# A change to a kernel

A Trainium2 kernel in raw Bass. Each change is traced through the code before it is run; then its result is given, and at the end why.

## The inputs

From the reference program:

~~~python
D_MODEL = 2048
BATCH = 1
SEQ = 256
DEPTH = 1
CHUNK = 64
D_MIX = D_MODEL
D_LRU = D_MIX // 2
N_LRU_HEADS = 8
LRU_HEAD_DIM = D_LRU // N_LRU_HEADS
D_SC = D_MIX - D_LRU
N_SC_GROUPS = 16
SC_GROUP_DIM = D_SC // N_SC_GROUPS
LRU_CONV_W = 4
SC_CONV_W = 3
RG_C = 8.0
D_FF = 5632
EPS = 1e-6
D_IN = 2 * D_LRU + 3 * D_SC
kernel_name = "hybrid_rglru_shortconv_macaron_block"
_drawn_inputs = setup_inputs
def setup_inputs(seed: int = 0) -> dict:
    key = jax.random.key(seed)
    ks = jax.random.split(key, 32)
    f32 = jnp.float32
    def nrm(k, shape, fan_in):
        return jax.random.normal(k, shape, f32) * (fan_in ** -0.5)
    def gain(k, shape):
        return 1.0 + 0.05 * jax.random.normal(k, shape, f32)
    L = DEPTH
    u = jax.random.uniform(ks[20], (L, D_LRU), f32, 0.9, 0.999)
    a0 = u ** (1.0 / RG_C)
    lam = jnp.log(a0) - jnp.log1p(-a0)
    return {
        "x": jax.random.normal(ks[0], (BATCH, SEQ, D_MODEL), f32),
        "ffn1_pre_g": gain(ks[1], (L, D_MODEL)),
        "ffn1_w_gate": nrm(ks[2], (L, D_MODEL, D_FF), D_MODEL),
        "ffn1_w_up": nrm(ks[3], (L, D_MODEL, D_FF), D_MODEL),
        "ffn1_w_down": nrm(ks[4], (L, D_FF, D_MODEL), D_FF),
        "ffn1_post_g": gain(ks[5], (L, D_MODEL)),
        "mix_pre_g": gain(ks[6], (L, D_MODEL)),
        "w_in": nrm(ks[7], (L, D_MODEL, D_IN), D_MODEL),
        "lru_conv_w": nrm(ks[8], (L, LRU_CONV_W, D_LRU), LRU_CONV_W),
        "lru_conv_b": 0.01 * jax.random.normal(ks[9], (L, D_LRU), f32),
        "lru_w_r": nrm(ks[10], (L, N_LRU_HEADS, LRU_HEAD_DIM, LRU_HEAD_DIM), LRU_HEAD_DIM),
        "lru_b_r": 0.01 * jax.random.normal(ks[11], (L, N_LRU_HEADS, LRU_HEAD_DIM), f32),
        "lru_w_i": nrm(ks[12], (L, N_LRU_HEADS, LRU_HEAD_DIM, LRU_HEAD_DIM), LRU_HEAD_DIM),
        "lru_b_i": 0.01 * jax.random.normal(ks[13], (L, N_LRU_HEADS, LRU_HEAD_DIM), f32),
        "lru_lambda": lam,
        "sc_conv_w": nrm(ks[14], (L, SC_CONV_W, D_SC), SC_CONV_W),
        "w_out": nrm(ks[15], (L, D_MIX, D_MODEL), D_MIX),
        "mix_post_g": gain(ks[16], (L, D_MODEL)),
        "ffn2_pre_g": gain(ks[17], (L, D_MODEL)),
        "ffn2_w_gate": nrm(ks[18], (L, D_MODEL, D_FF), D_MODEL),
        "ffn2_w_up": nrm(ks[19], (L, D_MODEL, D_FF), D_MODEL),
        "ffn2_w_down": nrm(ks[21], (L, D_FF, D_MODEL), D_FF),
        "ffn2_post_g": gain(ks[22], (L, D_MODEL)),
    }
def setup_inputs(seed=0):
    import zlib
    import numpy as np
    out = dict(_drawn_inputs(seed))
    spreads = {}
    factors = {'lru_conv_b': 3.309, 'lru_b_r': 64.0, 'lru_b_i': 52.549, 'ffn2_post_g': 3.577}
    for name, (base, spread) in spreads.items():
        noise = np.random.default_rng([zlib.crc32(name.encode()), seed]).standard_normal(out[name].shape)
        drawn = base * np.exp(spread * noise) if base else spread * noise
        out[name] = __import__('jax').numpy.asarray(drawn.astype(out[name].dtype))
    for name, factor in factors.items():
        out[name] = (out[name] * factor).astype(out[name].dtype)
    return out
~~~

## The kernel

This version passes the check below. Parts that the changes do not touch are left out, as marked.

~~~python
import concourse.bass as bass
from concourse import mybir
from contextlib import ExitStack
P = 128
TOK = 2
W = 512
GK = 2
SLOTS = 4
EPS = 1e-6
def hybrid_block_kernel(nc, x, f1_pre, f1_wg, f1_wu, f1_wd, f1_post, mix_pre, w_in, conv_w, conv_b,
                        w_r, b_r, w_i, b_i, lam, sc_w, w_out, mix_post, f2_pre, f2_wg, f2_wu, f2_wd,
                        f2_post, out):
    f32, f32r = mybir.dt.float32, mybir.dt.float32r
    ALU, ACT, AX = mybir.AluOpType, mybir.ActivationFunctionType, mybir.AxisListType
    ds = bass.ds
    D, F = f1_wg.shape[1], f1_wg.shape[2]
# ... lines 17 to 20 left out
    T = TOK * P
    KD, KF = D // P, F // P
    MC = W // P
    NC = D // W
    FC = F // W
    JC = DL // W
    GP, GF = KD // GK, KF // GK
# ... lines 28 to 36 left out
    before, uses, last_use, count = [], [], [None] * SLOTS, [0] * SLOTS
# ... lines 38 to 42 left out
    class Place:
        def __init__(self, g0, it=0, stride=0):
            self.g0, self.it, self.stride = g0, it, stride
        def slot(self, j):
            return slots[self.g0 + j]
        def count(self, j):
            return self.it * self.stride + (self.g0 + j + 1)
        def first(self, j):
            return before[self.g0 + j] is None
        def freed(self, j):
            return self.it * self.stride + (before[self.g0 + j] + 1)
        def loaded(self, j):
            g = self.g0 + j
            per = 16 * (uses[g + self.stride] - uses[g]) if self.stride else 0
            return self.it * per + 16 * uses[g]
# ... lines 58 to 71 stand in the diff
    FORM[0, "D2"] = n_forms
# ... lines 73 to 82 stand in the diff
    for k in range(SLOTS, GF - 2, 2):
        KK += [k + 1, k]
    DS = tuple(g for g, k in enumerate(KK) if k % 2 == 0 and (SLOTS + 2 if g < GF else SLOTS) <= k < GF - 2)
    ND, NF_D = len(DS), (GF - 2 - SLOTS) // 2
    N1, N5, N6, N7, N2, N4, N3, N8 = range(8)
    S1, S2, S4, D1 = range(4)
# ... lines 89 to 95 stand in the diff
    w_in_v, w_out_v = rows(w_in), rows(w_out)
    x_v, out_v = rows(x), rows(out)
    keep = nc.dram_tensor("resid_keep", [P, TOK, D], f32, kind="Internal").ap()
    ctx = ExitStack()
    with ctx:
        def sb(name, shape, dt=f32):
            return ctx.enter_context(nc.sbuf_tensor(name, shape, dt))
        def sem(name):
            return ctx.enter_context(nc.semaphore(name))
        ring_at = (nc.sbuf_base + 31) // 32 * 32
        raw = sb("raw", [P, SLOTS, GK, W])
        w_hi = sb("w_hi", [P, SLOTS, GK, W], f32r)
# ... lines 108 to 129 left out
        first = (nc.sbuf_base + 31) // 32 * 32
# ... lines 131 to 143 left out
        xf32, _ = at("xf32", [P, n_forms, 2, P], 0)
        x32, _ = at("x32", [P, KD, T], o)
        tsum, _ = at("tsum", [P, 2, 3, W], o)
# ... lines 147 to 153 left out
        u_raw = [over(f"u_raw{n}", [P, 2, 4, W], f32, a) for n, a in enumerate((ring_at, resid_at))]
# ... lines 155 to 176 left out
        D_FORMS = (slice(0, NF_D - 1), slice(NF_D - 1, NF_D))
# ... lines 178 to 183 left out
        def unit(ring_of, p):
            return ring_of[p % 4 // 2][:, p % 2]
# ... lines 186 to 214 left out
        def part(t):
            return slice(t * P, t * P + P)
# ... lines 217 to 257 left out
        y_ready = sem("y_ready")
        y_hi = sem("y_hi")
        y_lo = sem("y_lo")
        stored = sem("stored")
        unit_raw = [sem(f"unit_raw{n}") for n in range(4)]
        pair_raw = [sem(f"pair_raw{n}") for n in range(2)]
        pair_sum = [sem(f"pair_sum{n}") for n in range(2)]
        pair_used = sem("pair_used")
        unit_hi, unit_lo = sem("unit_hi"), sem("unit_lo")
        unit_used = sem("unit_used")
        sums_done = sem("sums_done")
        t_hi_done, t_lo_done = sem("t_hi_done"), sem("t_lo_done")
# ... lines 270 to 276 left out
        form_sum, form_hi, form_lo = sem("form_sum"), sem("form_hi"), sem("form_lo")
# ... lines 278 to 287 left out
        rest_ready = sem("rest_ready")
        rest_added = sem("rest_added")
# ... lines 290 to 296 stand in the diff
        def pair_sem(f, g):
            return (ds_count(f, g) - 1) % 2
# ... lines 299 to 301 left out
            return NU * f + p + 1
        def ds_count(f, p):
# ... lines 304 to 322 stand in the diff
            3 * KD + HEADS * n for n in (0, TAPS_A, TAPS_A + 1, TAPS_A + 2, TAPS_A + 3, TAPS_A + 4))
        HI_FIRST = ("split:0 hi:0 split:1 hi:1 split:2 split:3 hi:2 hi:3 split:4 hi:4 split:5 hi:5 "
# ... lines 325 to 347 left out
        def _(sync):
# ... lines 349 to 353 left out
            def load_gain(g, first=0, end=D):
                sync.dma_start(gpost[:, first:end], g[:, first:end].broadcast_to([P, end - first])).then_inc(gpost_in, 16)
# ... lines 356 to 369 left out
            def ffn(f):
                up, down = starts[f"up{f + 1}"], starts[f"down{f + 1}"]
                w_gate, w_up, w_down = ffn_w[f]
                for j in range(GP):
                    load_chunk(Place(up), w_gate, 0, [j])
# ... lines 375 to 379 left out
                for j in range(GP):
                    load_chunk(Place(up + GP), w_up, 0, [j])
                    if f == 1 and j == 3:
# ... lines 383 to 391 stand in the diff
                        sync.wait_ge(unit_used, unit_count(f, (0, HALVES - 1), 4 + g))
                    else:
# ... lines 394 to 397 left out
                    k, b = GK * KK[g], d_raw[d_place(g)]
                    if g in DS:
                        sync.dma_start(b[:, B12], w_down[:, k + 1, first + W:first + 2 * W]
# ... lines 401 to 404 left out
                    else:
                        sync.dma_start(b.rearrange("p (k n) c -> p k (n c)", k=GK),
                                       w_down[:, k:k + GK, first:first + 2 * W]).then_inc(d_full[g % 4], 16)
# ... lines 408 to 421 left out
            def load_half(f, w, q):
                it, c = q
                for p in range(GP):
                    if q[1] == 0 and p < 4:
                        old = Place(starts[f"up{f + 1}"])
                        if p < 2:
                            sync.wait_ge(lo_ready, old.count(2 * GP - 3 + 2 * p))
                        elif p == 2:
                            sync.wait_ge(blk_sq, NBLK * (2 * f + 1))
                            if f:
                                sync.wait_ge(resid_kept, 16)
# ... lines 433 to 447 stand in the diff
                        sync.dma_start(raw_u[:, B21:B22 + 1].rearrange("p n c -> p (n c)"),
                                       w[:, GK * p, cols(0, 2)]).then_inc(unit_raw[p % 4], 16)
                        sync.dma_start(raw_u[:, B11], w[:, GK * p + 1, cols(0, 1)]).then_inc(unit_raw[p % 4], 16)
                    else:
                        sync.dma_start(raw_u.rearrange("p (k n) c -> p k (n c)", k=GK),
                                       w[:, GK * p:GK * p + GK, cols(0, 2)]).then_inc(unit_raw[p % 4], 16)
            X_LOADS = ((0, 1), (2,), (3,), (4, 5, 6, 7), (), (), (), ())
            ffn(0)
            for q, (kind, jc) in enumerate(Z):
# ... lines 457 to 473 left out
        def _(pool):
# ... lines 475 to 495 left out
            def forms(f):
                for k, (t, c) in enumerate(BLOCKS):
                    pool.wait_ge(blk_lo, NBLK * 2 * f + k + 1)
                    tiles = slice(MC * c, MC * c + MC)
                    pool.tensor_tensor(x32[:, tiles, part(t)], xT_hi[:, tiles, part(t)].bitcast(f32),
                                       xT_lo[:, tiles, part(t)].bitcast(f32), ALU.add).then_inc(x32_done, 1)
                pool.wait_ge(x32_done, NBLK * (f + 1))
                def form(name, p):
                    return xf32[:, FORM[p, name]:FORM_END:6, 1]
                def tile(p, k, t):
                    return x32[:, 2 * p + k:KD:4, part(t)]
                base = NF * f
                pool.tensor_tensor(form("D1", 0), tile(0, 1, 0), tile(0, 1, 1), ALU.subtract).then_inc(form_sum, 1)
                pool.tensor_tensor(xf32[:, FORM[0, "D2"], 1], x32[:, 0, part(0)], x32[:, 0, part(1)], ALU.subtract
                                   ).then_inc(form_sum, 1)
                pool.tensor_tensor(form("D1", 1), tile(1, 1, 0), tile(1, 1, 1), ALU.subtract).then_inc(form_sum, 1)
                pool.tensor_tensor(form("D2", 1), tile(1, 0, 0), tile(1, 0, 1), ALU.subtract).then_inc(form_sum, 1)
                pool.tensor_tensor(form("S1", 0), tile(0, 1, 1), tile(0, 0, 1), ALU.add).then_inc(form_sum, 1)
                pool.wait_ge(form_sum, base + 5)
# ... lines 515 to 529 stand in the diff
                    pool.wait_ge(d_b12[n], d_pairs(f, g))
                    pool.dma_start(d_raw[d_place(g)][:, B12], ffn_w[f][2][:, GK * KK[g] + 1, first:first + W],
                                   accum_op=ALU.add).then_inc(d_pair[n], 16)
# ... lines 533 to 549 left out
        def _(act):
# ... lines 551 to 590 left out
            def hand_over(r):
                pl = Place(starts[PHASE[r]])
                act.wait_ge(cst_ready, min(r, 1) + 1)
                for what, n in order(HI_FIRST if r == 0 else HI):
                    if what == "split":
                        split(pl, n)
                    elif what == "hi":
# ... lines 598 to 600 left out
            def hidden_copy(f, r, src, first, t):
                act.wait_ge(hid_xp, r)
                tiles = slice(first, first + MC) if isinstance(first, int) else ds(first, MC)
                sc.copy(hT32[:, tiles, part(t)], bank(src).rearrange("p (m q) -> p m q", q=P)).then_inc(hT_out, 1)
            def pair_copy(f, q, n, src=XB):
                t, k = n // 2, n % 2
                it, c = q
                i = c // 2 - 1
# ... lines 609 to 615 stand in the diff
                    act.wait_ge(form_sum, NF * f + n + 1)
                    sc.copy(xf[:, FORMS[n], 0], xf32[:, FORMS[n], 1]).then_inc(form_hi, 1)
            FORMS_AT = {GP + 5: (0, 1), GP + 6: (2,), GP + 7: (3,)}
            def first_chunks(f):
                pl = Place(starts[f"up{f + 1}"])
                for j in range(GP, 2 * GP):
# ... lines 622 to 627 left out
                    form_hi_of(f, *FORMS_AT.get(j, ()))
                half_hi(f, (0, 0), 0)
                form_hi_of(f, 4, 5, 6)
# ... lines 631 to 635 left out
            def half_hi(f, q, p):
                act.wait_ge(unit_raw[p % 4], raw_count(f, q, p))
# ... lines 638 to 651 stand in the diff
                act.wait_ge(bank_done, lin(q, 5, 5 * HALVES * f + 1))
                if c == 0:
                    act.wait_ge(hid_done, TOK * (f + 1))
                elif c % 2 == 0:
                    act.wait_ge(pair_hid, lin(q, 1, TOK * PAIRS * f))
                else:
                    act.wait_ge(hid_xp, lin(q, TOK, ROUNDS * f))
                sc.copy(product(q, 0), bank(M1)).then_inc(m1_out, 1)
            def half_copy(f, q, n):
                if q[1] == 0 and n < TOK:
                    hidden_copy(f, ROUNDS * f + n + 1, XB, 0, n)
                elif q[1] and q[1] % 2 == 0:
                    pair_copy(f, q, n)
            def gate_silu(f, q):
                if q[1] % 2:
                    act.wait_ge(evac, lin(q, EVAC, EVAC * HALVES * f))
# ... lines 668 to 670 left out
            def half_steps(f, q, last=False):
                after = (q[0], q[1] + 1)
# ... lines 673 to 681 stand in the diff
                half_copy(f, q, 1)
                sums_hi(f, q, 6)
                half_hi(f, q, 7)
                half_copy(f, q, 2)
                if last:
                    act.wait_ge(unit_used, unit_count(f, q, 2))
                    hidden_hi(f, 0)
                    hidden_hi(f, 1)
                    m1_copy(f, q)
                else:
                    half_hi(f, after, 0)
                    m1_copy(f, q)
                    sums_hi(f, after, 0)
                    half_hi(f, after, 1)
                half_copy(f, q, 3)
# ... lines 697 to 701 left out
            def summed_chunks(g0, n_groups, hook):
                with act.Fori(0, NC - 1) as it:
                    pl = Place(g0 + n_groups, it, n_groups)
                    for j in range(n_groups):
                        if j == hook:
                            act.wait_ge(w_used, pl.count(-1))
                            for t in range(TOK):
                                bank_square(it, t)
                        split(pl, j)
            def ffn(f):
                up, down = starts[f"up{f + 1}"], starts[f"down{f + 1}"]
# ... lines 713 to 721 stand in the diff
                act.wait_ge(unit_used, unit_count(f, (0, HALVES - 1), 6))
                hidden_hi(f, 2)
                down_hi(f, 2)
                act.wait_ge(unit_used, unit_count(f, (0, HALVES - 1), 7))
                hidden_hi(f, 3)
                down_hi(f, 3)
                for n in range(2 * TOK):
                    pair_copy(f, (0, HALVES), n, M5 + n)
# ... lines 730 to 816 left out
            def gates(jc, what, ms):
# ... lines 818 to 832 left out
                if what == "root":
                    act.wait_ge(tanh_done, MC * (jc + 1))
# ... lines 835 to 844 left out
            def mixer_steps(q, j):
# ... lines 846 to 853 left out
                if (q, j) in Y_PART:
                    n = Y_PART[q, j]
                    act.wait_ge(y_ready, n + 1)
                    sc.copy(hT_hi[:, MC * n:MC * n + MC, :], yy[:]).then_inc(y_hi, 1)
# ... lines 858 to 871 left out
        def _(dve):
# ... lines 873 to 895 left out
            def update(d, n, t, c):
# ... lines 897 to 902 left out
                ve.scalar_tensor_tensor(out=resid[:, t, columns(c)], in0=bank(2 * c + t),
                                        scalar=rstd[:, 0, t:t + 1], in1=resid[:, t, columns(c)],
                                        op0=ALU.mult, op1=ALU.add).then_inc(resid_new, 1)
# ... lines 906 to 932 left out
            def pre_norm(r):
# ... lines 934 to 936 left out
                ve.tensor_scalar(mean[:, 1, :], tot[:, 1, :], 1 / D, EPS, ALU.mult, ALU.add).then_inc(mean_pre, 1)
# ... lines 938 to 943 left out
            def pair_hidden(f, q, t):
                dve.wait_ge(act_ready, lin(q, 1, TOK * PAIRS * f + t))
                dve.wait_ge(evac, lin(q, EVAC, EVAC * (HALVES * f + 1)))
                ve.scalar_tensor_tensor(out=half(q)[t][:], in0=half(q)[t][:], scalar=rstd[:, 1, t:t + 1],
                                        in1=half((0, 0))[t][:], op0=ALU.mult, op1=ALU.mult).then_inc(pair_hid, 1)
            def hidden_lo(f, b):
                dve.wait_ge(hT_hi_done, FC * f + b + 1)
                if b >= 2:
                    dve.wait_ge(d_form, 8 * f + (8 if b >= FC - 2 else 4))
                tiles = slice(MC * b, MC * b + MC)
                ve.tensor_tensor(hT_lo[:, tiles], hT32[:, tiles], hT_hi[:, tiles].bitcast(f32), ALU.subtract
                                 ).then_inc(hT_lo_done, 1)
# ... lines 956 to 962 stand in the diff
            FORMS_AT = {GP + 5: (0, 1), GP + 6: (2,), GP + 7: (3,)}
            def first_chunks(f):
                pl = Place(starts[f"up{f + 1}"])
                for j in range(GP, 2 * GP):
# ... lines 967 to 970 left out
                    split(pl, j)
                    form_lo_of(f, *FORMS_AT.get(j, ()))
# ... lines 973 to 996 stand in the diff
                base, banks = EVAC * HALVES * f, 5 * HALVES * f
                for j in js:
                    if j == 0:
                        dve.wait_ge(m1_out, lin(q, 1, HALVES * f + 1))
                        dve.wait_ge(bank_done, lin(q, 5, banks + 2))
# ... lines 1002 to 1008 stand in the diff
                        ins = ve.tensor_tensor(e[0], bank(M2), e[0], ALU.add)
                    elif j == 3:
                        dve.wait_ge(evac, lin(q, EVAC, base + 2))
                        ins = ve.tensor_tensor(e[1], bank(M3), e[1], ALU.subtract)
                    elif j == 4:
                        dve.wait_ge(bank_done, lin(q, 5, banks + 5))
                        ins = ve.tensor_tensor(e[3], bank(M5), e[2], ALU.subtract)
                    elif j == 5:
                        dve.wait_ge(evac, lin(q, EVAC, base + 4))
                        ins = ve.tensor_tensor(e[1], bank(M5), e[1], ALU.add)
                    else:
                        dve.wait_ge(evac, lin(q, EVAC, base + 5))
                        dve.wait_ge(unit_used, unit_count(f, q, GP - 1))
                        ins = ve.tensor_tensor(e[2], bank(M4), e[2], ALU.add)
                    ins.then_inc(evac, 1)
            def half_steps(f, q):
                it, c = q
                prev, after = (it, c - 1), (it, c + 1)
                if c:
                    bank_sums(f, prev, range(EVAC))
                else:
                    hidden(f)
                half_lo(f, q, 1)
                half_sums(f, q, 2)
                if c and c % 2 == 0:
# ... lines 1034 to 1046 stand in the diff
                half_lo(f, q, 7)
                if c < HALVES - 1:
                    seven_first(f, after)
            def seven_first(f, q):
                half_sums(f, q, 0)
                half_lo(f, q, 0)
                sums_lo(f, q, 0)
            def summed_chunks(d, g0, n_groups, hook):
                with dve.Fori(0, NC - 1) as it:
                    for j in range(n_groups):
                        if j == hook:
                            for t in range(TOK):
                                gain_bank(d, it, t)
                        split(Place(g0 + n_groups, it, n_groups), j)
            def ffn(f):
# ... lines 1062 to 1064 left out
                half_lo(f, (0, 0), 0)
                form_lo_of(f, 4, 5, 6)
# ... lines 1067 to 1075 stand in the diff
                down_lo(f, 0)
                bank_sums(f, last, range(2))
# ... lines 1078 to 1133 left out
            def down_form(f, n, late=False):
                units = D_FORMS[late]
# ... lines 1136 to 1140 left out
                if n == S1:
                    if late:
                        dve.wait_ge(hT_out, ROUNDS * (f + 1))
                    else:
                        dve.wait_ge(unit_used, unit_count(f, (0, HALVES - 1), GP - 1))
# ... lines 1146 to 1161 left out
            def down_lo(f, p):
# ... lines 1163 to 1166 left out
                ve.tensor_tensor(d_lo[n][:], d_raw[n][:], d_hi[n][:].bitcast(f32), ALU.subtract).then_inc(d_lo_done, 1)
            def down_sums(f, p):
# ... lines 1169 to 1175 left out
                ve.tensor_tensor(dsum[:, U2], b[:, B12], b[:, B22], ALU.subtract).then_inc(d_sums, 1)
                dve.wait_ge(d_sums, 2 * ds_count(f, p) - 1)
                ve.tensor_tensor(dsum[:, V4:V3 + 1], b[:, B21:B11 + 1:2], dsum[:, U2:U2 + 1].broadcast_to([P, 2, W]),
                                 ALU.subtract).then_inc(d_sums, 1)
            def down_sums_lo(f, p):
                dve.wait_ge(dsum_hi_done, ds_count(f, p))
                ve.tensor_tensor(dsum_lo[:], dsum[:], dsum_hi[:].bitcast(f32), ALU.subtract).then_inc(dsum_lo_done, 1)
            def down_rest(f, pair):
# ... lines 1184 to 1189 left out
                ve.tensor_tensor(n12, total(N6), n11, ALU.add).then_inc(rest_ready, 1)
                dve.wait_ge(n7_done, 2 * f + pair + 1)
                dve.wait_ge(rest_ready, done + 1)
                ve.tensor_tensor(n21, n12, total(N7), ALU.subtract).then_inc(rest_ready, 1)
                ve.tensor_tensor(n12, total(N5), n12, ALU.subtract).then_inc(rest_ready, 1)
                dve.wait_ge(rest_ready, done + 2)
                ve.tensor_tensor(n22, total(N5), n21, ALU.subtract).then_inc(rest_ready, 1)
# ... lines 1197 to 1252 left out
            def lru_conv(jc, m):
                hd = jc * MC + m
                dve.wait_ge(z_taken, 2 * Z.index(("lru", jc)) + 2)
                if jc:
                    dve.wait_ge(head_mm, MC * jc)
                conv(xc, m, 0, TAPS_A, CONV_W + hd, cst[:, CONV_B + hd:CONV_B + hd + 1], xc_ready)
            def lru(jc, what):
                if what == "ix":
                    dve.wait_ge(head_sig, jc * MC + MC)
# ... lines 1262 to 1294 left out
            def short_conv(jc, m):
                ft = jc * MC + m
                dve.wait_ge(z_taken, 2 * Z.index(("x", jc)) + 2)
# ... lines 1298 to 1306 left out
            def mixer_steps(q, j):
# ... lines 1308 to 1317 left out
                if (q, j) in Y_PART:
                    n = Y_PART[q, j]
                    dve.wait_ge(y_hi, n + 1)
                    ve.tensor_tensor(hT_lo[:, MC * n:MC * n + MC, :], yy[:],
                                     hT_hi[:, MC * n:MC * n + MC, :].bitcast(f32), ALU.subtract).then_inc(y_lo, 1)
# ... lines 1323 to 1343 left out
        def _(pe):
# ... lines 1345 to 1422 left out
            def pair_transpose(f, q, n, dst):
                t, k = n // 2, n % 2
                pe.wait_ge(pair_hid, lin(q, 1, TOK * PAIRS * f + t - 1))
                if dst == XB:
                    pe.wait_ge(hT_out, lin(q, TOK, ROUNDS * f + n - TOK))
# ... lines 1428 to 1434 left out
            def half_unit(f, q, p):
                c = q[1]
                a12, a22, a11, a21 = ((xT_hi[:, 2 * p + k, part(t)], xT_lo[:, 2 * p + k, part(t)])
                                      for k in range(2) for t in range(2))
                def form(name):
                    n = FORM[p, name]
                    return xf[:, n, 0], xf[:, n, 1]
                def raw_of(b):
                    return unit(u_hi, p)[:, b], unit(u_lo, p)[:, b]
                def plain(m, x1, b1, x2, b2):
                    three(bank(m), x1, *raw_of(b1), c == 0 and p == 0, False)
                    return three(bank(m), x2, *raw_of(b2), False, p == GP - 1)
# ... lines 1447 to 1452 stand in the diff
                    if end:
                        last.then_inc(bank_done, 1)
                    last = plain(M2, a11, B11, a12, B21)
                    if end:
                        last.then_inc(bank_done, 1)
                    last = plain(M5, a21, B12, a22, B22)
                    if end:
                        last.then_inc(bank_done, 1)
# ... lines 1461 to 1471 stand in the diff
                    if emptied:
                        pe.wait_ge(m1_out, lin(q, 1, HALVES * f))
                    last = three(bank(M1), a11, *raw_of(B11), first, end)
                    if end:
                        last.then_inc(bank_done, 1)
                def m5():
                    if emptied:
                        pe.wait_ge(evac, lin(q, EVAC, done + 6))
                    three(bank(M5), form("S1"), *raw_of(B12), emptied, False).then_inc(pair_used, 1)
# ... lines 1481 to 1484 left out
                if emptied:
                    pe.wait_ge(evac, lin(q, EVAC, done + 3))
                three(bank(M2), a12, *raw_of(B21), emptied, False)
                if emptied:
                    pe.wait_ge(evac, lin(q, EVAC, done + 4))
                three(bank(M3), form("S4"), *raw_of(B22), emptied, False)
                if emptied:
                    m5()
# ... lines 1493 to 1499 stand in the diff
                if emptied:
                    pe.wait_ge(evac, lin(q, EVAC, done + 7))
# ... lines 1502 to 1504 left out
                last = three(bank(M7), form("D1"), *sum_of(V3), first, end)
                last.then_inc(unit_used, 1)
            def half_steps(f, q):
                c = q[1]
                for p in range(GP):
                    half_unit(f, q, p)
                    if c == 0 and p in (3, 4):
                        hidden_transpose(f, p - 3)
                    if c and c % 2 == 0 and 3 <= p < 3 + 2 * TOK:
                        pair_transpose(f, q, p - 3, XB)
            def ffn(f):
# ... lines 1516 to 1520 left out
                for j in range(GP):
                    group(Place(up + GP), j, xT_hi, xT_lo, j, GP, (bank(2), bank(3)))
# ... lines 1523 to 1531 stand in the diff
                pe.wait_ge(evac, EVAC * (HALVES * (f + 1) - 1) + 2)
                pe.wait_ge(hT_out, ROUNDS * (f + 1) - 2 * TOK)
                for g in range(GF):
                    if g % 2 == 0:
                        pe.wait_ge(hT_lo_done, FC * f + g // 2 + 1)
                    down_unit(f, g)
                    if g == 1:
                        for n in range(2 * TOK):
                            pair_transpose(f, (0, HALVES), n, M5 + n)
# ... lines 1541 to 1544 left out
            def down_unit(f, g):
# ... lines 1546 to 1564 left out
                first, end = g in (DS[0], GF + 3), g in (DS[ND - NF_D - 1], DS[-1])
# ... lines 1566 to 1665 left out
def kernel(**inputs):
# ... lines 1667 to 1672 left out
    for name in _INS:
        a = _np.ascontiguousarray(inputs[name])
        arrays[f"in_{name}"] = a
        args.append(nc.dram_tensor(f"in_{name}", a.shape, _mybir.dt.from_np(a.dtype), kind="ExternalInput").ap())
    shape = tuple(inputs["x"].shape)
    args.append(nc.dram_tensor("out_0", shape, _mybir.dt.float32, kind="ExternalOutput").ap())
# ... lines 1679 to 1681 left out
~~~

## The check

Each version is built for the chip and then run in the instruction-level simulator with its race detector on. The run must end, and the outputs must be finite and agree with the reference within bounds. A version can fail by a data race, a semaphore race, a deadlock, NaN or inf, wrong values, a read of memory that it has not written, or a refusal by the build. The simulator fills memory that was never written with NaN and refuses most reads of bytes that still belong to an earlier tile.

## Change 1, to the kernel above

~~~diff
--- before.py
+++ after.py
@@ -58,14 +58,18 @@
     PAIRS = (FC - 1) // 2
     HALVES = 2 * PAIRS
     UNITS = HALVES * GP
-    SEVEN = (0, 2, 4, 6)
-    NS = len(SEVEN)
+    TURN = 4
+    SEVEN = [(2, 4, 6)] + [(0, 2, 3, 4, 6) if c % 2 else (0, 2, 4, 6) for c in range(1, HALVES)]
+    LAST_SEVEN = SEVEN[0][-1]
+    first_seven = [sum(len(x) for x in SEVEN[:c]) for c in range(HALVES + 1)]
+    NS = first_seven[HALVES]
+    turn_sevens = first_seven[1 + TURN] - first_seven[1]
     B21, B22, B11, B12 = range(4)
     U2, V4, V3 = range(3)
     M1, M6, M7, XB, M5, M4, M2, M3 = range(8)
     FORM, n_forms = {}, 0
     for p in range(GP):
-        for name in (("D1", "S1", "S2", "S4") if p in SEVEN else ("D2", "D1")):
+        for name in (("D1", "S1", "S2", "S4") if p % 2 == 0 else ("D2", "D1")):
             FORM[p, name] = n_forms
             n_forms += 1
     FORM_END = n_forms
@@ -73,10 +77,14 @@
     n_forms += 1
     FORMS = [slice(FORM[p, name], FORM_END, 6) for p, name in ((0, "D1"), (1, "D1"), (1, "D2"), (0, "S1"), (0, "S2"), (0, "S4"))]
     FORMS.insert(1, slice(FORM[0, "D2"], n_forms))
+    for name in ("S1", "S2", "S4"):
+        FORM[3, name] = n_forms
+        n_forms += 1
+        FORMS.append(slice(FORM[3, name], n_forms))
     NF = len(FORMS)
     ROUNDS = TOK + 2 * TOK * PAIRS
     EVAC = 7
-    assert FC == 2 * PAIRS + 1 and SEVEN == (0, 2, 4, 6) and NS % 2 == 0
+    assert FC == 2 * PAIRS + 1 and HALVES == 2 + 2 * TURN and NS % 2 == turn_sevens % 2 == 0
     DU = GF - SLOTS
     NU = GF + DU
     KK = list(range(GF)) + [GF - 2, GF - 1]
@@ -89,7 +97,7 @@
     assert GF == 22 and NC == 4 and len(KK) == NU and NF_D == 8 and DS[-1] == NU - 1
     def lin(q, a, b):
         it, c = q
-        return a * c + b if isinstance(it, int) else it * (2 * a) + (a * c + b)
+        return a * c + b if isinstance(it, int) else it * (TURN * a) + (a * c + b)
     def rows(w):
         return w[0].rearrange("(k p) n -> p k n", p=P)
     ffn_w = {0: (rows(f1_wg), rows(f1_wu), rows(f1_wd)), 1: (rows(f2_wg), rows(f2_wu), rows(f2_wd))}
@@ -290,7 +298,7 @@
         kept_out = sem("kept_out")
         pair_done = sem("pair_done")
         def seven(q, p):
-            return p in SEVEN and (q[1] > 0 or p > 0)
+            return p in SEVEN[q[1]]
         def d_loaded(f, p):
             loads = [32 if g in DS else 16 for g in range(p % 4, NU, 4)]
             return f * sum(loads) + sum(loads[:p // 4 + 1])
@@ -304,19 +312,29 @@
             return ND * f + DS.index(p) + 1
         def unit_count(f, q, p):
             return lin(q, GP, UNITS * f + p + 1)
-        def seven_count(f, q, n):
-            return lin(q, NS, NS * HALVES * f + n + 1 - (f + 1))
-        def sums_count(f, q, n):
-            return lin(q, 2 * NS, 2 * (NS * HALVES * f + n + 1 - (f + 1)))
+        def turns(q, a, b):
+            it, c = q
+            return b if isinstance(it, int) else it * a + b
+        def seven_place(q, p):
+            return first_seven[q[1]] + SEVEN[q[1]].index(p)
+        def seven_count(f, q, p):
+            return turns(q, turn_sevens, NS * f + seven_place(q, p) + 1)
+        def sums_count(f, q, p, back=0):
+            return turns(q, 2 * turn_sevens, 2 * (NS * f + seven_place(q, p) + 1) - back)
+        def seven_sem(q, p):
+            return seven_place(q, p) % 2
+        def pair_count(f, q, p):
+            return turns(q, 8 * turn_sevens, 16 * (NS // 2 * f + seven_place(q, p) // 2 + 1))
+        def raw_loads(c, p):
+            return [32 if r in SEVEN[c] else 16 for r in range(p % 4, p + 1, 4)]
         def raw_count(f, q, p):
-            per = 32 if p in SEVEN else 16
-            return lin(q, 2 * per, per * (UNITS // 4 * f + p // 4 + 1) - (16 * (f + 1) if p % 4 == 0 else 0))
-        def pair_count(f, q, n):
-            return lin(q, 32, 16 * (NS // 2 * HALVES * f + n // 2 + 1 - (0 if n % 2 else f + 1)))
-        def seven_used(f, q, n, back):
-            n -= back
-            q = (q[0], q[1] + n // NS)
-            return unit_count(f, q, SEVEN[n % NS])
+            halves = [sum(raw_loads(c, p % 4 + 4)) for c in range(HALVES)]
+            return turns(q, sum(halves[1:1 + TURN]),
+                         sum(halves) * f + sum(halves[:q[1]]) + sum(raw_loads(q[1], p)))
+        def two_back(f, q, p):
+            n = seven_place(q, p) - 2
+            c = max(c for c in range(HALVES) if first_seven[c] <= n)
+            return unit_count(f, (q[0], c), SEVEN[c][n - first_seven[c]])
         BLOCKS = [(0, 0), (0, 1), (1, 0), (1, 1), (0, 2), (0, 3), (1, 2), (1, 3)]
         NBLK = len(BLOCKS)
         CONV_W, CONV_B, B_R, B_I, LAM, SC_W = (
@@ -383,9 +401,9 @@
                         sync.wait_ge(resid_new, 2 * NBLK)
                         sync.dma_start(keep, resid[:]).then_inc(resid_kept, 16)
                 load_half(f, w_gate, (0, 0))
-                with sync.Fori(0, PAIRS - 1) as it:
-                    load_half(f, w_up, (it, 1))
-                    load_half(f, w_gate, (it, 2))
+                with sync.Fori(0, (HALVES - 2) // TURN) as it:
+                    for c in range(1, 1 + TURN):
+                        load_half(f, (w_gate, w_up)[c % 2], (it, c))
                 load_half(f, w_up, (0, HALVES - 1))
                 for g in range(NU):
                     if g < 4:
@@ -433,15 +451,15 @@
                     first = W + 2 * W * (c // 2)
                     def cols(b, n):
                         return (slice(first + b * W, first + b * W + n * W) if isinstance(it, int)
-                                else ds(it * (2 * W) + (first + b * W), n * W))
+                                else ds(it * (TURN * W) + (first + b * W), n * W))
                     raw_u = unit(u_raw, p)
                     if seven(q, p):
-                        n = SEVEN.index(p)
-                        if q[1] or n > 2:
-                            sync.wait_ge(pair_used, seven_count(f, q, n - 2))
-                        elif n == 2:
-                            sync.wait_ge(unit_used, unit_count(f, q, 0))
-                        sync.dma_start(raw_u[:, B12], w[:, GK * p + 1, cols(1, 1)]).then_inc(pair_raw[n % 2], 16)
+                        old, r = ((it, c), p - 4) if p >= 4 else ((it, c - 1), p + 4)
+                        if old[1] >= 0 and seven(old, r):
+                            sync.wait_ge(pair_used, seven_count(f, old, r))
+                        elif old[1] >= 0:
+                            sync.wait_ge(unit_used, unit_count(f, old, r))
+                        sync.dma_start(raw_u[:, B12], w[:, GK * p + 1, cols(1, 1)]).then_inc(pair_raw[seven_sem(q, p)], 16)
                     if q[1] or p >= 4:
                         sync.wait_ge(unit_used, unit_count(f, q, p - 4))
                     if seven(q, p):
@@ -515,15 +533,21 @@
                 pool.tensor_tensor(form("S2", 0), form("S1", 0), tile(0, 1, 0), ALU.subtract).then_inc(form_sum, 1)
                 pool.wait_ge(form_sum, base + 6)
                 pool.tensor_tensor(form("S4", 0), tile(0, 0, 0), form("S2", 0), ALU.subtract).then_inc(form_sum, 1)
+                def one(name):
+                    return xf32[:, FORM[3, name], 1]
+                pool.tensor_tensor(one("S1"), x32[:, 7, part(1)], x32[:, 6, part(1)], ALU.add).then_inc(form_sum, 1)
+                pool.wait_ge(form_sum, base + 8)
+                pool.tensor_tensor(one("S2"), one("S1"), x32[:, 7, part(0)], ALU.subtract).then_inc(form_sum, 1)
+                pool.wait_ge(form_sum, base + 9)
+                pool.tensor_tensor(one("S4"), x32[:, 6, part(0)], one("S2"), ALU.subtract).then_inc(form_sum, 1)
             def pair_sums(f):
                 for q in range(HALVES):
-                    for n, p in enumerate(SEVEN):
-                        if not seven((0, q), p):
-                            continue
+                    for p in SEVEN[q]:
                         first = W + 2 * W * (q // 2)
-                        pool.wait_ge(pair_raw[n % 2], pair_count(f, (0, q), n))
+                        n = seven_sem((0, q), p)
+                        pool.wait_ge(pair_raw[n], pair_count(f, (0, q), p))
                         pool.dma_start(unit(u_raw, p)[:, B12], ffn_w[f][q % 2][:, GK * p + 1, first:first + W],
-                                       accum_op=ALU.add).then_inc(pair_sum[n % 2], 16)
+                                       accum_op=ALU.add).then_inc(pair_sum[n], 16)
             def down_pairs(f):
                 for g in DS:
                     n, first = pair_sem(f, g), 2 * W * (g // GF)
@@ -609,7 +633,7 @@
                 r = ROUNDS * f + TOK + 2 * TOK * i + n + 1
                 first = MC * (1 + 2 * i + k)
                 if not isinstance(it, int):
-                    r, first = it * (2 * TOK) + r, it * (2 * MC) + first
+                    r, first = it * (TURN * TOK) + r, it * (TURN * MC) + first
                 hidden_copy(f, r, src, first, t)
             def form_hi_of(f, *ns):
                 for n in ns:
@@ -638,14 +662,13 @@
                 if q[1] == 0 and p < 2:
                     act.wait_ge(w_used, Place(starts[f"up{f + 1}"]).count(2 * GP - 3 + 2 * p))
                 if seven(q, p):
-                    act.wait_ge(pair_sum[SEVEN.index(p) % 2], pair_count(f, q, SEVEN.index(p)))
+                    act.wait_ge(pair_sum[seven_sem(q, p)], pair_count(f, q, p))
                 sc.copy(unit(u_hi, p), unit(u_raw, p)).then_inc(unit_hi, 1)
             def sums_hi(f, q, p):
-                n = SEVEN.index(p)
-                if q[1] or n > 2:
-                    act.wait_ge(unit_used, seven_used(f, q, n, 2))
-                act.wait_ge(sums_done, sums_count(f, q, n))
-                u = (q[1] * NS + n) % 2
+                u = seven_sem(q, p)
+                if seven_place(q, p) > 1:
+                    act.wait_ge(unit_used, two_back(f, q, p))
+                act.wait_ge(sums_done, sums_count(f, q, p))
                 sc.copy(t_hi[u][:], tsum[:, u]).then_inc(t_hi_done, 1)
             def m1_copy(f, q):
                 it, c = q
@@ -673,9 +696,13 @@
                 half_hi(f, q, 2)
                 sums_hi(f, q, 2)
                 half_hi(f, q, 3)
+                if seven(q, 3):
+                    sums_hi(f, q, 3)
                 half_hi(f, q, 4)
                 sums_hi(f, q, 4)
                 half_hi(f, q, 5)
+                if q[1] == 0:
+                    form_hi_of(f, 7, 8, 9)
                 half_copy(f, q, 0)
                 half_hi(f, q, 6)
                 gate_silu(f, q)
@@ -713,9 +740,9 @@
                 hand_over(2 * f)
                 first_chunks(f)
                 half_steps(f, (0, 0))
-                with act.Fori(0, PAIRS - 1) as it:
-                    half_steps(f, (it, 1))
-                    half_steps(f, (it, 2))
+                with act.Fori(0, (HALVES - 2) // TURN) as it:
+                    for c in range(1, 1 + TURN):
+                        half_steps(f, (it, c))
                 half_steps(f, (0, HALVES - 1), True)
                 down_hi(f, 0)
                 down_hi(f, 1)
@@ -956,7 +983,7 @@
             def form_lo_of(f, *ns):
                 for n in ns:
                     dve.wait_ge(form_hi, NF * f + n + 1)
-                    if n in (4, 5):
+                    if n in (4, 5, 7, 8):
                         dve.wait_ge(form_sum, NF * f + n + 2)
                     ve.tensor_tensor(xf[:, FORMS[n], 1], xf32[:, FORMS[n], 1], xf[:, FORMS[n], 0].bitcast(f32),
                                      ALU.subtract).then_inc(form_lo, 1)
@@ -973,24 +1000,25 @@
             def half_lo(f, q, p):
                 dve.wait_ge(unit_hi, unit_count(f, q, p))
                 if seven(q, p):
-                    dve.wait_ge(sums_done, sums_count(f, q, SEVEN.index(p)))
+                    dve.wait_ge(sums_done, sums_count(f, q, p))
                 ve.tensor_tensor(unit(u_lo, p), unit(u_raw, p), unit(u_hi, p).bitcast(f32), ALU.subtract
                                  ).then_inc(unit_lo, 1)
             def half_sums(f, q, p):
-                n = SEVEN.index(p)
+                n = seven_sem(q, p)
                 dve.wait_ge(unit_raw[p % 4], raw_count(f, q, p))
-                dve.wait_ge(pair_sum[n % 2], pair_count(f, q, n))
-                if q[1] or n >= 2:
-                    dve.wait_ge(unit_used, seven_used(f, q, n, 2))
-                b, u = unit(u_raw, p), tsum[:, (q[1] * NS + n) % 2]
+                dve.wait_ge(pair_sum[n], pair_count(f, q, p))
+                if seven_place(q, p) > 1:
+                    dve.wait_ge(unit_used, two_back(f, q, p))
+                elif seven_place(q, p) == 1:
+                    dve.wait_ge(form_sum, NF * (f + 1))
+                b, u = unit(u_raw, p), tsum[:, n]
                 ve.tensor_tensor(u[:, U2], b[:, B12], b[:, B22], ALU.subtract).then_inc(sums_done, 1)
-                dve.wait_ge(sums_done, lin(q, 2 * NS, 2 * (NS * HALVES * f + n - (f + 1)) + 1))
+                dve.wait_ge(sums_done, sums_count(f, q, p, 1))
                 ve.tensor_tensor(u[:, V4:V3 + 1], b[:, B21:B11 + 1:2], u[:, U2:U2 + 1].broadcast_to([P, 2, W]),
                                  ALU.subtract).then_inc(sums_done, 1)
             def sums_lo(f, q, p):
-                n = SEVEN.index(p)
-                u = (q[1] * NS + n) % 2
-                dve.wait_ge(t_hi_done, seven_count(f, q, n))
+                u = seven_sem(q, p)
+                dve.wait_ge(t_hi_done, seven_count(f, q, p))
                 ve.tensor_tensor(t_lo[:, u], tsum[:, u], t_hi[u][:].bitcast(f32), ALU.subtract).then_inc(t_lo_done, 1)
             def bank_sums(f, q, js):
                 e = [product(q, b) for b in range(4)]
@@ -1002,7 +1030,7 @@
                         ins = ve.tensor_tensor(e[1], bank(M6), e[0], ALU.add)
                     elif j == 1:
                         dve.wait_ge(evac, lin(q, EVAC, base + 1))
-                        dve.wait_ge(unit_used, unit_count(f, q, SEVEN[-1]))
+                        dve.wait_ge(unit_used, unit_count(f, q, LAST_SEVEN))
                         ins = ve.tensor_tensor(e[2], e[1], bank(M7), ALU.subtract)
                     elif j == 2:
                         dve.wait_ge(bank_done, lin(q, 5, banks + 4))
@@ -1034,13 +1062,19 @@
                     pair_hidden(f, prev, 0)
                 half_lo(f, q, 2)
                 sums_lo(f, q, 2)
+                if seven(q, 3):
+                    half_sums(f, q, 3)
                 half_lo(f, q, 3)
+                if seven(q, 3):
+                    sums_lo(f, q, 3)
                 half_sums(f, q, 4)
                 if c and c % 2 == 0:
                     pair_hidden(f, prev, 1)
                 half_lo(f, q, 4)
                 sums_lo(f, q, 4)
                 half_lo(f, q, 5)
+                if c == 0:
+                    form_lo_of(f, 7, 8, 9)
                 half_sums(f, q, 6)
                 half_lo(f, q, 6)
                 sums_lo(f, q, 6)
@@ -1067,9 +1101,9 @@
                 half_steps(f, (0, 0))
                 if f == 0:
                     softplus("end")
-                with dve.Fori(0, PAIRS - 1) as it:
-                    half_steps(f, (it, 1))
-                    half_steps(f, (it, 2))
+                with dve.Fori(0, (HALVES - 2) // TURN) as it:
+                    for c in range(1, 1 + TURN):
+                        half_steps(f, (it, c))
                 last = (0, HALVES - 1)
                 half_steps(f, last)
                 hidden_lo(f, 0)
@@ -1447,6 +1481,8 @@
                 pe.wait_ge(unit_lo, unit_count(f, q, p))
                 if c == 0 and p < 3:
                     pe.wait_ge(form_lo, NF * f + (2, 4, 7)[p])
+                elif c == 1 and p == 3:
+                    pe.wait_ge(form_lo, NF * (f + 1))
                 if not seven(q, p):
                     end = p == GP - 1
                     last = plain(M3, form("D1"), B12, form("D2"), B22)
@@ -1461,11 +1497,10 @@
                     last = plain(M4, a21, B11, a22, B21)
                     last.then_inc(unit_used, 1)
                     return
-                n = SEVEN.index(p)
-                first, end = n == (0 if c else 1), n == NS - 1
+                first, end = p == SEVEN[c][0], p == SEVEN[c][-1]
                 emptied = first and c > 0
                 done = EVAC * (HALVES * f - 1)
-                u = (c * NS + n) % 2
+                u = seven_sem(q, p)
                 def sum_of(b):
                     return t_hi[u][:, b], t_lo[:, u, b]
                 def m1():
@@ -1493,7 +1528,7 @@
                 if first and c == 0:
                     pe.wait_ge(silu_done, TOK * (f + 1))
                     m1()
-                pe.wait_ge(t_lo_done, seven_count(f, q, n))
+                pe.wait_ge(t_lo_done, seven_count(f, q, p))
                 last = three(bank(M6), form("S2"), *sum_of(U2), first, end)
                 if end:
                     last.then_inc(bank_done, 1)
@@ -1523,9 +1558,9 @@
                 if f == 0:
                     pe.wait_ge(cst_ready, 2)
                 half_steps(f, (0, 0))
-                with pe.Fori(0, PAIRS - 1) as it:
-                    half_steps(f, (it, 1))
-                    half_steps(f, (it, 2))
+                with pe.Fori(0, (HALVES - 2) // TURN) as it:
+                    for c in range(1, 1 + TURN):
+                        half_steps(f, (it, c))
                 last = (0, HALVES - 1)
                 half_steps(f, last)
                 pe.wait_ge(m1_out, HALVES * (f + 1))
~~~

### Trace

1. The hunks in order.
- Constants: `SEVEN` becomes per half; `NS` is redefined; `TURN`, `first_seven`, `turn_sevens`, `LAST_SEVEN` appear.
- Forms: three new forms for p=3; `NF` and the size of `xf32` grow.
- `lin`: stride per trip becomes `TURN * a`.
- Counters: `seven_count`, `sums_count`, `pair_count`, `raw_count`, `two_back`, `seven_sem`.
- SP: loop of four halves per trip; `load_half` gets new waits and puts B12 on `pair_raw[seven_sem]`.
- Pool: three new sums on `x32`; `pair_sums` follows `SEVEN[q]`.
- ACT: p=3 sums, forms 7 to 9, `tsum`/`t_hi` index by place.
- DVE: the same, with a `form_sum` wait at place 1.
- PE: a `form_lo` wait at c=1, p=3; first/end by `SEVEN[c]`.

2. Constants. GP=8, FC=11, PAIRS=5, HALVES=10, so the loop has (10-2)//4 = 2 trips over c=1..4, then half 9. `SEVEN` lengths are 3,5,4,5,4,5,4,5,4,5. `first_seven` is 0,3,8,12,17,21,26,30,35,39,44. NS=44 and turn_sevens=21-3=18, both even, so the assert holds.

3. Do counts agree on trip 1? (1,1) is real half 5, place 3+18=21, equal to `first_seven[5]`. (1,0) with p=4 gives place 1+18=19; real half 4 has 17+2=19. `pair_count` adds 8*18=144=16*9 per trip, nine uses of each parity. `raw_count` adds halves 1..4 per trip, with 32 for a seven and 16 otherwise, which matches the two DMAs on `unit_raw` against one. Columns add `TURN * W` = two pairs of 2W/2 halves, that is 4W. `pair_copy` adds 8 rounds and 16 tiles, two pairs each. All close by arithmetic. `product` and `half` are left out; they already served changing c.

4. Forms. FORM_END=24, D2 of p=0 is 24, the new ones 25, 26, 27, n_forms=28, NF=10. S1 = x32[7,t1]+x32[6,t1], S2 = S1 - x32[7,t0], S4 = x32[6,t0] - S2: the same formulas as for even p. Pool waits base+8 before S2 and base+9 before S4, so each read follows its writer. Does the in-place low part overwrite S1 before S2 has read it? `if n in (4, 5, 7, 8)` waits `form_sum` n+2: 9 for form 7, 10 for form 8. Closed.

5. `tsum` and `x32` both start at `o`. A `tsum` half is 3*512*4 = 6 KiB; an `x32` tile is 1 KiB. `tsum[:,0]` covers tiles 0-5 and `tsum[:,1]` tiles 6-11. The new sums read tiles 6 and 7. Place 0 writes only tiles 0-5, after `form_lo_of(f, 4, 5, 6)` has implied seven forms finished. Place 1 waits `form_sum` NF*(f+1), all ten. Closed. The growth is 3 KiB per partition; the total cannot be formed from the printed lines.

6. First reads of the new forms: PE at c=1, p=3 waits `form_lo` NF*(f+1), the tenth; DVE writes forms 7-9 in half 0 after `half_lo(5)`, and ACT copies them after `half_hi(5)`. Nothing in that chain waits for half 1, so no cycle.

7. `tsum`, `t_hi`, `t_lo` reuse. Half 1 has p=0,2,3,4,6 at places 3,4,5,6,7, buffers 1,0,1,0,1. Place 5 waits `two_back` = place 3 = unit (1,0); place 6 waits (1,2); place 7 waits (1,3). At (1,1), p=0: place 3-2=1, unit (it,0) p=4. Closed. Deadlock? DVE's `half_sums(3)` needs PE to finish unit 0, whose `half_lo` and `sums_lo` were issued in `seven_first`, and ACT's `sums_hi(after, 0)` precedes. `half_sums(6)` needs unit 3, whose `sums_lo` is earlier. No cycle.

8. PE banks: with c odd, p=3 takes the seven path; `first` stays p=0 (p=2 when c=0) and `end` p=6, and p=7 still ends the plain banks, so `bank_done` stays at five per half. Closed.

9. B12 buffers in SP. In half c, p=3 has old = (c-1, 7), which is not a seven, so SP waits `unit_used` for that unit. The buffer is free. Data is closed; the semaphore remains.

10. Which DMAs share a `pair_raw`? Before, the places alternated 0,2,4,6, so places n and n+2 were p and p-4: the same buffer. The wait `pair_used` for n-2 therefore also ordered the semaphore. Now, in half 1:
- p=0, place 3, `pair_raw[1]`, issued after `pair_used` of (0,4).
- p=2, place 4, `pair_raw[0]`, after `pair_used` of (0,6).
- p=3, place 5, `pair_raw[1]`, after `unit_used` of (0,7).
- p=4, place 6, `pair_raw[0]`, after `pair_used` of (1,0).

Question: has p=0's B12 landed, and has Pool passed its wait, before SP issues p=3's?

11. Values, f=0. Place 1 left `pair_raw[1]` at 16. Place 3 takes it to 32, place 5 to 48. Pool waits `pair_raw[1]` at 16*(3//2+1)=32 for p=0. SP's only waits between the two loads are `unit_used` of (0,4), (0,5), (0,6), (0,7) and `pair_used` of (0,6). Unit (0,7) on PE needs `unit_lo` of p=7. DVE issues `half_lo(f, q, 7)` before `seven_first(f, after)`, which is where half 1's p=0 is first consumed. ACT likewise does `half_hi(f, q, 7)` before `half_hi(f, after, 0)`. PE's plain path at p=7 waits for nothing of half 1. No printed wait leads from place 3's landing to the issue of place 5.

12. Can the SP queue supply that order? The Trainium skill's DMA page says completion is not FIFO per issuing engine, and that two DMAs in flight sharing one semaphore can satisfy a wait before the first has landed; it asks for one semaphore per slot in flight. So Pool's wait for 32 can be met by part of place 3's increments and part of place 5's. Pool would then start the accumulate on p=0's B12 before the plain load is in.

13. The neighbours. Place 6 (p=4) shares `pair_raw[0]` with place 4 (p=2), yet waits `pair_used` of (1,0), which says nothing of p=2. Place 7 (p=6) shares with place 5 (p=3) but waits `pair_used` of (1,2). On Pool, `pair_sum[1]` takes the accumulates of places 3 and 5 as well; Pool waits only on `pair_raw` between them, so ACT's and DVE's waits on `pair_sum[1]` for p=0 have the same weakness. Even halves keep p and p-4 paired. Half 0 does as well: place 2 (p=6) waits `pair_used` of p=2, place 0.

14. Weighing. Counts, forms, `tsum` reuse, banks and wait cycles close. What stays open is the sharing of `pair_raw` and `pair_sum` by places two apart that no longer use the same unit buffer, first met at half 1, p=0 against p=3. In usual timing the earlier DMA lands long before, so values would likely be right; the missing order is what a race detector should report, as a wait on a semaphore that two unordered increments can meet. The remaining doubt is whether the detector takes same-queue DMAs as ordered. The forecast is a semaphore race.

Verdict before the run: it fails with a semaphore race (chance of passing: 24 in 100).

### Result

The version failed with a semaphore race.

~~~text
SemaphoreRace: SP (I-240) increments semaphore 164:pair_raw1 from 32 to 48 and is not ordered after Pool (I-1741)'s wait for it >= 32, which can be met by SP (I-188) (incremented it to 32) and also by this update: on hardware the wait may pass after either.
~~~

## Trying a fix

Steps 10 to 13 found it: SP I-188 is place 3's load, I-240 place 5's, and Pool I-1741 is the wait for 32 on `pair_raw1`. Each load must wait for `pair_used` two places back, which covers places 6 and 7 and `pair_sum` too.

~~~diff
--- before.py
+++ after.py
@@ -460,4 +460,6 @@
                         elif old[1] >= 0:
                             sync.wait_ge(unit_used, unit_count(f, old, r))
+                        if seven_place(q, p) > 1:
+                            sync.wait_ge(pair_used, turns(q, turn_sevens, NS * f + seven_place(q, p) - 1))
                         sync.dma_start(raw_u[:, B12], w[:, GK * p + 1, cols(1, 1)]).then_inc(pair_raw[seven_sem(q, p)], 16)
                     if q[1] or p >= 4:
~~~

`pair_used` at place n-2 follows `unit_lo`, hence the ACT and DVE waits on `pair_sum` and, before them, Pool's wait on `pair_raw`; the next increment is then ordered after all three. The buffer waits stay. The new waits name units 0, 2 and 3 of an odd half, whose inputs SP has already issued, so no cycle appears. Left-out form storage or another hidden race remains the risk. Chance of passing: 80 in 100.

The patched version passed the check.

The run confirms that the added wait clears the report; the patched version was not run on a chip. The patch cures the fault by holding some loads back: in odd halves the B12 loads of p=3, 4 and 6 now wait for `pair_used` of the half's own units 0, 2 and 3. "Each load must wait" is too wide: the patch exempts places 0 and 1, and separate semaphores per unit buffer should also give the order. In even halves, and for p=0 and p=2 of odd halves, the added wait only repeats the one that stood there.

## Why change 1 failed

For a wait for at least a count, an uncounted increment is safe if it is ordered after the wait or after the increments counted; here it was ordered after neither. The starting kernel got that order from `seven_count(f, q, n - 2)`, which tied buffer reuse to semaphore reuse. By the Trainium skill's DMA page, early engine completions of the later DMA can fill the count, so a chip could accumulate before the plain load lands.

The trace in hindsight. Steps 10 to 12 decided it, and the values in step 11 are those of the message. Step 13's further pairs, places 4 with 6 and 5 with 7, and the same sharing of `pair_sum`, recount correctly but were not reported; the patched version's wait covers them. Step 14's doubt about same-queue DMAs did not save the version: the report shows that the shared queue did not order these two increments, and by the DMA page a DMA may run on several engines that finish independently. The forms, the `tsum` overlap and the 3 KiB growth stand unchanged in the patched version. Step 3 passed `product` and `half` without their lines, and step 5 could not form the space total; neither carried the verdict.

To carry over. When a change alters which DMAs share a semaphore, check each DMA against every wait on that semaphore that does not count it: its increments must be ordered after that wait, or after the increments which that wait counts. The release of its destination buffer alone does not show this.
